# A change to a kernel

A Trainium2 kernel in raw Bass. Each change is traced through the code before it is run; then its result is given, and at the end why.

## The inputs

From the reference program:

~~~python
D_MODEL = 1024
BATCH = 1
SEQ = 512
DEPTH = 2
GRID_W = 64
CTX_LEN = 256
HEAD_DIM = 128
A_Q_HEADS = 4
A_KV_HEADS = 2
B_Q_HEADS = 4
B_KV_HEADS = 2
A_GROUP = A_Q_HEADS // A_KV_HEADS
B_GROUP = B_Q_HEADS // B_KV_HEADS
A_QW = A_Q_HEADS * HEAD_DIM
A_KVW = A_KV_HEADS * HEAD_DIM
B_QW = B_Q_HEADS * HEAD_DIM
B_KVW = B_KV_HEADS * HEAD_DIM
ATTN_SECTIONS = (A_QW, A_KVW, A_KVW, B_QW, B_KVW, B_KVW)
ATTN_IN = A_QW + 2 * A_KVW + B_QW + 2 * B_KVW
ATTN_MIX = A_QW + B_QW
ATTN_SCALE = HEAD_DIM ** -0.5
Q_BLOCK = 128
WINDOW = 128
ROPE_THETA = 10000.0
ROPE_AXIS_DIM = HEAD_DIM // 2
GLA_HEADS = 4
GLA_KEY_DIM = D_MODEL // 2
GLA_VAL_DIM = D_MODEL
GLA_DK = GLA_KEY_DIM // GLA_HEADS
GLA_DV = GLA_VAL_DIM // GLA_HEADS
GLA_IN = 2 * GLA_KEY_DIM + 2 * GLA_VAL_DIM
GLA_GATE_RANK = 16
GLA_GATE_NORM = 16.0
GLA_CHUNK = 64
D_FF = 2816
CONV_W = 3
N_ATTN_LAYERS = (DEPTH + 1) // 2
N_GLA_LAYERS = DEPTH // 2
DEEPNORM_ALPHA = (2 * DEPTH) ** 0.25
EPS = 1e-6
def setup_inputs(seed: int = 0) -> dict:
    key = jax.random.key(seed)
    ks = jax.random.split(key, 23)
    def nrm(k, shape, scale):
        return jax.random.normal(k, shape, jnp.float32) * scale
    d, f = D_MODEL, D_FF
    na, ng = N_ATTN_LAYERS, N_GLA_LAYERS
    return {
        'x': nrm(ks[0], (BATCH, SEQ, d), 1.0),
        'c': nrm(ks[1], (BATCH, d), 1.0),
        'ctx': nrm(ks[2], (BATCH, CTX_LEN, d), 1.0),
        'c_ctx': nrm(ks[3], (d,), 1.0),
        'ada_w': nrm(ks[4], (DEPTH, d, 6 * d), 0.5 * d ** -0.5),
        'ada_b': nrm(ks[5], (DEPTH, 6 * d), 0.01),
        'ln_g': 1.0 + nrm(ks[6], (DEPTH, 2, d), 0.02),
        'ln_b': nrm(ks[7], (DEPTH, 2, d), 0.02),
        'ffn_w_up': nrm(ks[8], (DEPTH, d, 2 * f), d ** -0.5),
        'ffn_conv_w': nrm(ks[9], (DEPTH, CONV_W, 2 * f), CONV_W ** -0.5),
        'ffn_conv_b': nrm(ks[10], (DEPTH, 2 * f), 0.01),
        'ffn_w_down': nrm(ks[11], (DEPTH, f, d), DEEPNORM_BETA * f ** -0.5),
        'attn_w_in': nrm(ks[12], (na, d, ATTN_IN), d ** -0.5),
        'attn_q_norm': 1.0 + nrm(ks[13], (na, HEAD_DIM), 0.02),
        'attn_k_norm': 1.0 + nrm(ks[14], (na, HEAD_DIM), 0.02),
        'attn_sink': nrm(ks[15], (na, B_Q_HEADS), 0.5),
        'attn_w_out': nrm(ks[16], (na, ATTN_MIX, d), DEEPNORM_BETA * ATTN_MIX ** -0.5),
        'gla_w_in': nrm(ks[17], (ng, d, GLA_IN), d ** -0.5),
        'gla_w_a1': nrm(ks[18], (ng, 2, d, GLA_GATE_RANK), d ** -0.5),
        'gla_w_a2': nrm(ks[19], (ng, 2, GLA_GATE_RANK, GLA_KEY_DIM), GLA_GATE_RANK ** -0.5),
        'gla_b_a': 1.0 + nrm(ks[20], (ng, 2, GLA_KEY_DIM), 0.5),
        'gla_head_norm': 1.0 + nrm(ks[21], (ng, GLA_DV), 0.02),
        'gla_w_out': nrm(ks[22], (ng, GLA_VAL_DIM, d), DEEPNORM_BETA * GLA_VAL_DIM ** -0.5),
    }
def setup_inputs(seed=0):
    import zlib
    import numpy as np
    out = dict(_drawn_inputs(seed))
    spreads = {}
    factors = {'ctx': 4.134,
     'c_ctx': 3.07,
     'ada_b': 8.0,
     'ffn_conv_b': 25.443,
     'attn_q_norm': 8.0,
     'attn_k_norm': 8.0,
     'attn_sink': 64.0,
     'gla_w_a1': 3.751,
     'gla_w_a2': 3.864,
     'gla_b_a': 3.005,
     'gla_head_norm': 46.752}
    for name, (base, spread) in spreads.items():
        noise = np.random.default_rng([zlib.crc32(name.encode()), seed]).standard_normal(out[name].shape)
        drawn = base * np.exp(spread * noise) if base else spread * noise
        out[name] = jnp.asarray(drawn.astype(out[name].dtype))
    for name, factor in factors.items():
        out[name] = (out[name] * factor).astype(out[name].dtype)
    return out
~~~

## The kernel

This version passes the check below. Parts that the changes do not touch are left out, as marked.

~~~python
from contextlib import ExitStack, nullcontext
import concourse.bass as bass
from concourse import mybir
FP32 = mybir.dt.float32
FP32R = mybir.dt.float32r
ALU = mybir.AluOpType
ACT = mybir.ActivationFunctionType
AX = mybir.AxisListType
P = 128
D_MODEL = 1024
KT = D_MODEL // P
LAT = 512
CTX = 256
TOK = LAT + CTX
GRID_W = 64
HEAD_DIM = 128
# ... lines 17 to 20 left out
FT = D_FF // P
FF_GROUPS = (8, 8, 6)
CONV_W = 3
GLA_HEADS = 4
# ... lines 25 to 53 left out
VEC = {}
# ... lines 55 to 61 left out
        self.engine, self.sem, self.n, self.extra = engine, sem, 0, 0
# ... lines 63 to 66 left out
    def wait(self, value=None):
# ... lines 68 to 73 left out
def trunk(nc, x_in, vec_in, rep_in, slabs_in, first_in, ada_in, rope_in, band_in, eye_in, a2_in, level_in, out):
    ctx = ExitStack()
    with ctx:
        top = [(nc.sbuf_base + 31) // 32 * 32]
        def place(name, shape, dtype=FP32, at=None):
            size = 4
            for n in shape:
                size *= n
            where = top[0] if at is None else at
            if at is None:
                top[0] += (size + 31) // 32 * 32
            return nc.alloc_sbuf_tensor_at(name, [P, *shape], dtype, offset=where)
        h_res = place("h_res", [KT, TOK])
        x_at = top[0]
        x_hi = place("x_hi", [KT, TOK], FP32R)
        x_lo = place("x_lo", [KT, TOK], FP32R)
        hid_at = top[0]
        hid_hi = place("hid_hi", [KT, TOK], FP32R)
        hid_lo = place("hid_lo", [KT, TOK], FP32R)
        raw_at = top[0]
        raw = [place(f"raw{j}", [KT * P]) for j in range(4)]
        w_hi = [place(f"w_hi{j}", [KT * P], FP32R) for j in range(2)]
        w_lo = [place(f"w_lo{j}", [KT * P], FP32R) for j in range(2)]
        ada_at = top[0]
        ada_w = [place(f"ada_w{j}", [2, KT * P]) for j in range(2)]
        ada_w += [nc.alloc_sbuf_tensor_at(f"ada_w{j + 2}", [P, 2, KT * P], FP32, offset=hid_at + 8 * KT * P * j)
                  for j in range(6)]
        vec = place("vec", [N_VEC])
        mods = place("mods", [2, ADA_TILES, 2])
        cond = place("cond", [KT, 2])
        cond_rep_at = top[0]
# ... lines 105 to 111 stand in the diff
        place("chunk_sums", [4 * GLA_HEADS * 6 + 16])
        fused = place("fused", [2, KT, 2])
        small = place("small", [4, 6])
        free_at = top[0]
        assert free_at < nc.sbuf_usable_end
        def scratch(at, *shapes, dtype=FP32):
            got = []
            for name, shape in shapes:
                size = 4
                for n in shape:
                    size *= n
                got.append(nc.alloc_sbuf_tensor_at(name, [P, *shape], dtype, offset=at))
                at += (size + 31) // 32 * 32
            assert at <= nc.sbuf_usable_end, (shapes, at, nc.sbuf_usable_end)
            return got, at
        [qkv], _ = scratch(hid_at, ("qkv", [N_ATTN_IN, TOK]))
        [rope, square_a, rope_c, rope_s, junk_a, band], _ = scratch(
            free_at, ("rope", [2, LAT]), ("square_a", [3, TOK]), ("rope_c", [2, LAT]), ("rope_s", [2, LAT]),
            ("junk_a", [KT * P]), ("band", [3 * P]))
        [v_tok, row, head_r, probs, probs_t], _ = scratch(
            free_at, ("v_tok", [TOK // P, 4 * P]), ("row", [8, 8]), ("head_r", [6, TOK // P]), ("probs", [2, TOK]),
            ("probs_t", [2, TOK]))
        [junk_o], _ = scratch(free_at + 4 * 4 * TOK, ("junk_o", [KT * P]))
        [sum1, sum2, tmp, acc_g, acc_v, hid_f, sq_t], _ = scratch(
            free_at, ("sum1", [TOK]), ("sum2", [TOK]), ("tmp", [2, TOK]), ("acc_g", [TOK]), ("acc_v", [TOK]),
            ("hid_f", [TOK]), ("sq_t", [2, TOK]))
        [mod_t], _ = scratch(free_at + 2 * 4 * TOK, ("mod_t", [4, TOK]))
        [junk_f], _ = scratch(free_at + 7 * 4 * TOK, ("junk_f", [KT * P]))
        [gla_v, cum], _ = scratch(hid_at, ("gla_v", [TOK // P, 8 * P]), ("cum", [2, GLA_HEADS, TOK]))
        [a2, restart], _ = scratch(ada_at, ("a2", [2, GLA_HEADS * P]), ("restart", [TOK]))
        [gla_g], _ = scratch(ada_at, ("gla_g", [KT, LAT]))
        [gla_k, gla_q], gla_at = scratch(free_at, ("gla_k", [GLA_HEADS, TOK]), ("gla_q", [GLA_HEADS, LAT]))
        [soft], _ = scratch(gla_at, ("soft", [2, TOK]))
        [clipped, low], _ = scratch(cond_rep_at, ("clipped", [TOK]), ("low", [TOK]))
        [v_turn], _ = scratch(gla_at, ("v_turn", [2, TOK]))
        [k_out], k_out_end = scratch(cond_rep_at, ("k_out", [TOK]))
        level = nc.alloc_sbuf_tensor_at("level", [P, GLA_LEVELS, P], mybir.dt.uint8, offset=k_out_end)
        [q_in0], q_in_end = scratch(k_out_end + GLA_LEVELS * P, ("q_in0", [LAT]))
        assert q_in_end <= cond_rep_at + 8 * KT * P
        [q_in1, o_buf], _ = scratch(gla_at, ("q_in1", [LAT]), ("o_buf", [2, LAT]))
        q_in = [q_in0, q_in1]
        sides2 = nc.alloc_sbuf_tensor_at("sides2", [P, 2, LAT], FP32, offset=raw_at + 3 * 4 * KT * P)
        k_tok = nc.alloc_sbuf_tensor_at("k_tok", [P, 5, P], FP32, offset=raw_at)
# ... lines 155 to 162 stand in the diff
                 "hid_ready", "act_seq", "dve_seq", "pool_seq", "out_done", "ssq_done", "squared", "normed",
                 "roped", "rope_p", "v_turned", "v_copied", "score_done", "shift_done", "exp_done",
                 "probs_done", "turned", "turn_copied", "pv_done", "pv_copied", "o_hi", "residual", "summed",
# ... lines 166 to 169 left out
                 "k_copied", "s_prod", "s_done", "decay_done", "o_done", "o_sq", "o_ssq", "o_spread",
                 "o_r_copied", "o_std", "o_rms", "o_scaled", "o_gated", "o_hi_done", "o_ready", "exp_sink",
                 "var_done", "std2", "less_mean", "mean_done", "rms_done", "spread", "r_done", "squared_h",
                 "added", "sink_done", "key_r"]
        sem = {n: ctx.enter_context(nc.semaphore(n)) for n in names}
# ... lines 175 to 189 left out
        def col(name, k=0, n=1):
            return vec[:, bass.ds(VEC[name] + k, n)]
# ... lines 192 to 199 left out
            return pm[2 + tile % 4 // 2][:, 512 * (tile % 2):512 * (tile % 2) + 2]
        def spread_r(a, b):
            return pm[2][:, a:b]
# ... lines 203 to 209 stand in the diff
            return pm[0][:, 512 * (n % 2):512 * (n % 2) + LAT]
        def segments(b, z, h, src=None):
            m = 1 << b
            v = (cum[:, z, h, 0:LAT] if src is None else src).rearrange("p (n t) -> p n t", t=2 * m)
            mid = m - 1 if z == 0 else m
            return v[:, :, 0:m], v[:, :, m:2 * m], v[:, :, mid:mid + 1].to_broadcast([P, LAT // (2 * m), m])
# ... lines 216 to 218 left out
        def _(sp):
# ... lines 220 to 254 left out
            sp.dma_start(eye[:, :], eye_in).then_inc(sem["const_in"], 16)
# ... lines 256 to 312 left out
        def _(pe):
# ... lines 314 to 349 left out
            def spread(dst, per_token):
                return pe.matmul(dst, per_token.to_broadcast([P, P]), eye[:, :], start=True, stop=True)
            def stats(c, tokens=TOK):
# ... lines 353 to 358 left out
                last.then_inc(sem["stat_done"], 1)
                for j, ready, where in ((0, sem["mean_done"], spread_m), (2, sem["r_done"], spread_r)):
                    pe.wait_ge(ready, c + 1)
# ... lines 362 to 368 stand in the diff
                    last = pe.matmul(pm[c][:, a:a + 512], ones[0:1, 0:1].to_broadcast([1, P]), cond_rep[0:1, c, a:a + 512],
                                     start=True, stop=True)
# ... lines 371 to 388 left out
            def head_squares(h):
                pe.wait_ge(sem["squared"], h + 1)
                for t in range(TOK // P):
                    last = pe.matmul(pm[3][:, 6 * h + t:6 * h + t + 1], square(h)[:, t * P:(t + 1) * P], ones[:, 0:1],
# ... lines 393 to 531 left out
            with pe.Fori(0, 2) as i:
                def turn_v(u):
                    pe.wait_ge(sem["psum_free"], S_GLA_V + u + 1 + 4 * i)
                    pe.wait_ge(sem["v_copied"], TOK // P + u - 1 + 4 * i)
                    for t in range(TOK // P):
                        last = pe.transpose(pm[2 + u % 2][:, t * P:(t + 1) * P], v_turn[:, u % 2, t * P:(t + 1) * P],
                                            eye[:, :])
# ... lines 539 to 549 left out
            def turn_keys(q):
                pe.wait_ge(sem["k_done"], q + 1)
                if q >= 1:
# ... lines 553 to 565 stand in the diff
                last.then_inc(sem["s_prod"], 1)
            def gram(h, lv):
                n = LEVELS * h + lv
# ... lines 569 to 580 left out
            def head_output(h, pieces=range(4)):
                if 0 in pieces:
                    pe.wait_ge(sem["level_used"], LEVELS * (h + 1))
# ... lines 584 to 590 stand in the diff
                    for c in (2 * (piece % 2), 2 * (piece % 2) + 1):
                        dst = pm[3][:, 512 * vt + c * P:512 * vt + (c + 1) * P]
                        cs = slice(c * P, (c + 1) * P)
                        pe.matmul(dst, gla_v[:, c, v0:v0 + P], pairs[:, h % 2, cs], start=True, stop=False)
                        pe.matmul(dst, state(0, c)[:, vt * P:(vt + 1) * P], q_in[0][:, cs], start=False, stop=False)
# ... lines 596 to 609 stand in the diff
                    gram(h, b + 1)
                    if b == 0:
                        turn_keys(2 * h)
                    if h >= 1 and b in (1, 2):
                        head_output(h - 1, (2 * b - 2, 2 * b - 1))
                    if b == 2:
                        chunk_states(2 * h)
# ... lines 617 to 623 stand in the diff
                        gram(h + 1, 0)
# ... lines 625 to 631 stand in the diff
                slab(S_GLA_OUT, 0, u, o_hi2, o_lo2, LAT)
            stats(2, LAT)
            ffn(S_FFN1, 1, LAT)
            stats(3, LAT)
        @block.scalar
        def _(act):
            order = Order(act, sem["act_seq"])
            def split(s, slot):
                act.wait_ge(raw_in[slot % 4], 16 * (s // 4 + 1) if isinstance(s, int) else s)
                act.activation(w_hi[slot % 2][:, :], raw[slot % 4][:, :], ACT.Copy).then_inc(sem["split_hi"], 1)
            def step(base, i, u, evacuate, first=False):
# ... lines 643 to 647 left out
                if not (isinstance(s, int) and s + 2 >= N_SLABS):
                    act.wait_ge(raw_in[nxt % 4], 16 * (nxt // 4 + 1) + 16 * i)
                    act.activation(w_hi[nxt % 2][:, :], raw[nxt % 4][:, :], ACT.Copy).then_inc(sem["split_hi"], 1)
# ... lines 651 to 653 left out
            act.activation(cond[:, :, :].rearrange("p a b -> p (a b)"), col("cond", 0, 2 * KT), ACT.Silu).then_inc(
# ... lines 655 to 660 left out
            def modulate(n, first, tokens, scale, shift):
                act.wait_ge(sem["x_ready"], first + n - 3)
                for c, (a, b) in enumerate(HALVES if tokens == TOK else HALVES[:1]):
                    last = act.activation(mod_t[:, n % 4, a:b], h_res[:, n, a:b], ACT.Identity,
                                          bias=shift[:, n, c:c + 1], scale=scale[:, n, c:c + 1])
                last.then_inc(sem["mod_f"], 1)
            def high_part(n, first, tokens):
                act.wait_ge(sem["mod_f"], first + n + 1)
                act.activation(x_hi[:, n, 0:tokens], mod_t[:, n % 4, 0:tokens], ACT.Copy).then_inc(sem["x_hi_done"], 1)
            for n in range(KT):
# ... lines 671 to 674 left out
                for c, (a, b) in enumerate(HALVES):
                    last = act.activation(mod_t[:, n % 4, a:b], h_res[:, n, a:b], ACT.Identity,
                                          bias=mods[:, 0, SH1 + n, c:c + 1], scale=mods[:, 0, SC1 + n, c:c + 1])
                last.then_inc(sem["mod_f"], 1)
                high_part(n, 0, TOK)
            def copy_qkv(s, i, u, src):
                act.activation(qkv[:, s, :], src[:, 0:TOK], ACT.Copy).then_inc(sem["psum_free"], 1)
# ... lines 682 to 686 left out
            act.activation(head_r[:, :, :].rearrange("p a b -> p (a b)"), pm[3][:, 0:36], ACT.Sqrt, bias=col("eps"),
                           scale=1.0 / HEAD_DIM).then_inc(sem["std_done"], 1)
            for t in range(TOK // P):
                act.wait_ge(sem["v_turned"], t + 1)
                act.activation(v_tok[:, t, :], pm[t % 2][:, 0:4 * P], ACT.Copy).then_inc(sem["v_copied"], 1)
            def copy_turned(n):
                width = len(UNITS[n]["tiles"]) * P
                act.wait_ge(sem["turned"], n + 1)
                act.activation(probs_t[:, n % 2, 0:width], pm[n % 3][:, 0:width], ACT.Copy).then_inc(sem["turn_copied"], 1)
            def out_hi(n):
                u = UNITS[n]
                act.wait_ge(sem["pv_done"], n + 1)
                act.activation(x_hi[:, u["out"], u["q0"]:u["q0"] + P], weighed(n), ACT.Copy).then_inc(
                    sem["o_hi"], 1)
            def exponentiate(n):
# ... lines 702 to 707 left out
                act.activation(probs[:, n % 2, 0:width], pm[n % 3][:, 0:width], ACT.Exp, bias=r[:, 1:2],
                               scale=unit_scale(u), accum_out=r[:, 2:3]).then_inc(sem["exp_done"], 1)
                if u["sink"] is not None:
                    act.activation(r[:, 3:4], col("sink", u["sink"]), ACT.Exp, bias=r[:, 1:2], scale=-1.0).then_inc(
# ... lines 712 to 722 left out
            def residual_phase(base, layer, part, tokens, norm=None):
                act.wait_ge(sem["ada_taken"], 12 if base == S_ATTN_OUT else 24 * (layer + 1))
                def evacuate(s, i, u, src):
# ... lines 726 to 730 left out
                    for c, (a, b) in enumerate(halves):
                        last = act.activation(tmp[:, u % 2, a:b], src[:, a:b], ACT.Copy,
                                              scale=mods[:, layer, bass.ds(part + n, 1), c])
# ... lines 734 to 748 left out
            def norm_phase(c, tokens):
                act.wait_ge(sem["var_done"], c + 1)
                n = tokens // P
                act.activation(small[:, 2, 0:n], small[:, 1, 0:n], ACT.Sqrt, bias=col("eps")).then_inc(sem["std2"], 1)
                if c == 3:
                    for n in range(KT):
                        act.wait_ge(sem["centred"], KT * c + n + 1)
                        act.activation(h_res[:, n, 0:tokens], h_res[:, n, 0:tokens], ACT.Identity, bias=col("ln_b", KT * c + n),
                                       scale=col("ln_g", KT * c + n)).then_inc(sem["h_ready"], 1)
# ... lines 758 to 766 left out
            def ffn(base, layer, tokens):
                s0 = base
                done = FT * layer
                for g, tiles in enumerate(FF_GROUPS):
                    with act.Fori(0, tiles // 2) as i:
                        for u in range(4):
                            def evacuate(s, i, u, src):
# ... lines 774 to 778 left out
                                act.activation(acc[:, 0:tokens], src[:, 0:tokens], ACT.Identity,
                                               bias=vec[:, bass.ds(VEC["conv_b"] + 2 * FT * layer + tile, 1)],
                                               scale=vec[:, bass.ds(VEC["conv_w"] + 2 * FT * (CONV_W * layer + 1) + tile, 1)]
                                               ).then_inc(sem["lin_done"], 1)
                                if u % 2 == 1:
# ... lines 784 to 787 left out
                                    act.activation(hid_hi[:, bass.ds(2 * i + u // 2, 1), 0:tokens],
                                                   hid_f[:, 0:tokens].rearrange("p (a b) -> p a b", a=1), ACT.Copy).then_inc(sem["hid_split"], 1)
# ... lines 790 to 796 left out
            def take_low(s, i, u, src):
                act.activation(low[0:2 * GLA_RANK, :], src[0:2 * GLA_RANK, 0:TOK], ACT.Copy).then_inc(sem["psum_free"], 1)
                act.wait_ge(sem["psum_free"], s + 1)
                act.sem_inc(sem["low_done"], 1)
            def take_key(s, i, u, src):
                act.activation(gla_k[:, u - 1, :], src[:, 0:TOK], ACT.Copy).then_inc(sem["psum_free"], 1)
            def softplus(h):
                both_ways = (2 * h, 2 * h + 1)
                for j in both_ways:
# ... lines 806 to 808 left out
                    act.activation(soft[:, j % 2, :], pm[2 + j % 2][:, 0:TOK], ACT.Abs, bias=col("b_a", j)).then_inc(
# ... lines 810 to 814 left out
                for j in both_ways:
                    act.activation(soft[:, j % 2, :], soft[:, j % 2, :], ACT.Ln, bias=1.0).then_inc(sem["log_done"], 1)
            def take_query(s, i, u, src):
                act.activation(gla_q[:, u - 1 - GLA_HEADS, :], src[:, 0:LAT], ACT.Copy, scale=P ** -0.5).then_inc(sem["psum_free"], 1)
# ... lines 819 to 824 left out
            with act.Fori(0, 2) as i:
                def take_value(s, i, u, src):
                    act.wait_ge(sem["v_turned"], TOK // P + u - 1 + 4 * i)
                    act.activation(v_turn[:, u % 2, :], src[:, 0:TOK], ACT.Copy).then_inc(sem["psum_free"], 1)
                def copy_value(u):
                    act.wait_ge(sem["v_turned"], TOK // P + u + 1 + 4 * i)
                    act.activation(gla_v[:, :, bass.ds(4 * P * i + u * P, P)],
                                   pm[2 + u % 2][:, 0:TOK].rearrange("p (a b) -> p a b", b=P), ACT.Copy).then_inc(
# ... lines 833 to 845 left out
            act.activation(decay[:, :, :, :].rearrange("p a b c -> p (a b c)"),
                           chunk_sum[:, :, :, :].rearrange("p a b c -> p (a b c)"), ACT.Exp, scale=INV).then_inc(
                sem["decay_done"], 1)
            act.wait_ge(sem["decay_done"], 1)
            act.activation(chunk_sum[:, :, :, :].rearrange("p a b c -> p (a b c)"),
                           chunk_sum[:, :, :, :].rearrange("p a b c -> p (a b c)"), ACT.Copy, scale=INV).then_inc(
# ... lines 852 to 854 left out
            def key_decay(q):
# ... lines 856 to 858 left out
                if q % 2 == 0:
                    for c in SCAN[0]:
                        cs = slice(c * P, (c + 1) * P)
                        last = act.activation(k_out[:, cs], cum[:, 0, h, cs], ACT.Exp, bias=chunk_sum[:, 0, h, c:c + 1], scale=-INV)
                else:
                    last = act.activation(k_out[:, P:TOK], cum[:, 1, h, P:TOK], ACT.Exp, scale=INV)
                last.then_inc(sem["k_exp"], 1)
            def copy_keys(q):
                act.wait_ge(sem["k_turned"], q + 1)
                if q == 0:
# ... lines 869 to 876 stand in the diff
                act.activation(q_in[0][:, :], cum[:, 0, h, 0:LAT], ACT.Exp, scale=INV)
                for c in range(4):
                    cs = slice(c * P, (c + 1) * P)
                    last = act.activation(q_in[1][:, cs], cum[:, 1, h, cs], ACT.Exp, bias=chunk_sum[:, 1, h, c:c + 1], scale=-INV)
                last.then_inc(sem["q_exp"], 1)
            def diagonal(h):
# ... lines 883 to 886 left out
                if h >= 2:
                    act.wait_ge(sem["o_done"], h - 1)
                act.activation(pairs[:, h % 2, :], level_bank(n), ACT.Copy, scale=2.0).then_inc(sem["level_used"], 1)
            def square_output(h):
                act.wait_ge(sem["o_done"], h + 1)
                if h >= 1:
                    act.wait_ge(sem["o_ready"], 2 * h)
                for vt in range(2):
                    act.activation(o_buf[:, vt, :], pm[3][:, 512 * vt:512 * (vt + 1)], ACT.Square).then_inc(sem["o_sq"], 1)
# ... lines 896 to 906 stand in the diff
                    return
                act.wait_ge(sem["diff_done"], m + 1)
                act.activation(sides(m)[:, :, :], sides(m)[:, :, :], ACT.Exp, scale=INV).then_inc(sem["fade_done"], 1)
            def block_copy(h, b):
# ... lines 911 to 913 left out
                for p0 in range(0, P, m):
                    f0 = p0 ^ m
                    last = act.activation(chunks(pairs[p0:p0 + m, h % 2, :])[:, :, f0:f0 + m],
                                          chunks(level_bank(n)[p0:p0 + m, :])[:, :, f0:f0 + m], ACT.Copy)
# ... lines 918 to 921 left out
            for h in range(GLA_HEADS):
                for b in range(GLA_LEVELS):
# ... lines 924 to 936 left out
                            key_decay(2 * h + 2)
                    if h >= 1 and b == 5:
# ... lines 939 to 946 stand in the diff
            residual_phase(S_GLA_OUT, 1, G1, LAT, norm=2)
            norm_phase(2, LAT)
# ... lines 949 to 951 left out
        def _(dve):
# ... lines 953 to 957 left out
            def step(base, i, u, evacuate=None, first=False):
# ... lines 959 to 962 left out
                    rest(s + 2, base + u + 2)
                if evacuate is not None and not first:
# ... lines 965 to 971 stand in the diff
                    w = weights[:, half, :]
                    if half == 1:
                        order.wait(junk_written)
                    junk_written = order.mark(dve.tensor_tensor_reduce(
                        junk[:, :], w, cond_rep[:, 0, :], 1.0, 0.0, ALU.mult, ALU.add, to[:, half, 0:1]))
                    last = dve.tensor_tensor_reduce(w, w, cond_rep[:, 1, :], 1.0, 0.0, ALU.mult, ALU.add, to[:, half, 1:2])
                order.mark(last)
                order.wait()
            def take_pair(tile, src):
                got = mods[:, :, :, :].rearrange("p l n c -> p (l n) c")[:, bass.ds(tile, 2), :]
                bias = col("ada_b", tile, 2).unsqueeze(2).to_broadcast([P, 2, 2])
                dve.tensor_tensor(got, src, bias, ALU.add).then_inc(
# ... lines 984 to 989 left out
            dve.tensor_scalar(col("sink", 0, N_HEADS), col("sink", 0, N_HEADS), -1.0, None, ALU.mult).then_inc(
                sem["sink_done"], 1)
            dve.wait_ge(sem["rep_done"], 2)
            def first_scale(m, half):
# ... lines 994 to 998 left out
                order.mark(dve.tensor_tensor_reduce(junk_a[:, :], w, cond_rep[:, 0, :], 1.0, 0.0, ALU.mult, ALU.add,
# ... lines 1000 to 1025 left out
            def rotate(h):
# ... lines 1027 to 1031 left out
                if h < 6:
# ... lines 1033 to 1037 left out
                    dve.scalar_tensor_tensor(rope_c[:, b, :], z, g, rope[:, 0, :], ALU.mult, ALU.mult).then_inc(
# ... lines 1039 to 1041 left out
                else:
                    dve.tensor_tensor(rope_s[0:64, b, :], z[64:128, :], rope[64:128, 1, :], ALU.mult)
                    dve.tensor_tensor(rope_s[64:128, b, :], z[0:64, :], rope[0:64, 1, :], ALU.mult)
                    dve.tensor_tensor(rope_c[:, b, :], z, rope[:, 0, :], ALU.mult).then_inc(sem["rope_p"], 1)
# ... lines 1046 to 1059 left out
            dve.tensor_scalar(head_r[:, 0:N_HEADS, :], head_r[:, 0:N_HEADS, :], ATTN_SCALE, None, ALU.mult).then_inc(
                sem["rms_done"], 1)
            for h in range(N_KV):
# ... lines 1063 to 1066 left out
                dve.tensor_tensor(k, k, pm[2 + h][:, 0:TOK], ALU.mult).then_inc(sem["normed"], 1)
# ... lines 1068 to 1073 left out
            def shift(n):
# ... lines 1075 to 1080 left out
                if u["sink"] is None:
                    dve.tensor_scalar(r[:, 1:2], r[:, 0:1], unit_scale(u), -1.0, ALU.mult, ALU.mult).then_inc(
                        sem["shift_done"], 1)
                else:
                    dve.tensor_scalar(r[:, 1:2], r[:, 0:1], -ATTN_SCALE, col("sink", u["sink"]), ALU.mult, ALU.min).then_inc(
                        sem["shift_done"], 1)
            def normalise(n):
# ... lines 1088 to 1099 left out
                dve.tensor_scalar(probs[:, n % 2, 0:width], probs[:, n % 2, 0:width], r[:, 6:7], None,
                                  ALU.mult).then_inc(sem["probs_done"], 1)
# ... lines 1102 to 1114 left out
            def residual_phase(base, tokens, scale, norm=None, beside=None, per=0):
# ... lines 1116 to 1119 left out
                def evacuate(s, i, u, src):
                    n = 4 * i + u
                    dve.wait_ge(sem["psum_free"], s + 1)
                    dve.scalar_tensor_tensor(tile_of(n, tokens), tile_of(n, tokens), scale,
                                             tmp[:, u % 2 if not isinstance(n, int) else n % 2, 0:tokens],
                                             ALU.mult, ALU.add).then_inc(sem["residual"], 1)
# ... lines 1126 to 1150 left out
            def fuse(c):
                g, b = col("ln_g", KT * c, KT), col("ln_b", KT * c, KT)
                layer, scale, shift_ = ((0, SC2, SH2), (1, SC1, SH1), (1, SC2, SH2))[c]
# ... lines 1154 to 1163 left out
            def norm_phase(c, tokens):
# ... lines 1165 to 1167 left out
                dve.tensor_copy(small[:, 0, 0:n], pm[2][:, 0:n]).then_inc(sem["mean_done"], 1)
# ... lines 1169 to 1171 left out
                dve.tensor_tensor(small[:, 1, 0:n], pm[2][:, 6:6 + n], small[:, 1, 0:n], ALU.subtract).then_inc(
                    sem["var_done"], 1)
                dve.wait_ge(sem["std2"], c + 1)
                dve.reciprocal(small[:, 2, 0:n], small[:, 2, 0:n]).then_inc(sem["r_done"], 1)
                dve.wait_ge(sem["spread"], 2 * c + 1)
                for n in range(KT + 2):
# ... lines 1178 to 1180 left out
                    if n == 2:
                        dve.wait_ge(sem["spread"], 2 * c + 2)
                    if n >= 2:
                        dve.wait_ge(sem["less_mean"], KT * c + n - 1)
                        dve.tensor_tensor(h_res[:, n - 2, 0:tokens], h_res[:, n - 2, 0:tokens], spread_r(0, tokens),
                                          ALU.mult).then_inc(sem["centred"], 1)
                if c == 3:
                    return
                for n in range(KT):
                    dve.wait_ge(sem["mod_f"], KT * (c + 1) + n + 1)
                    dve.wait_ge(sem["centred"], KT * c + n + 1)
                    dve.tensor_scalar(h_res[:, n, 0:tokens], h_res[:, n, 0:tokens], g[:, n:n + 1], b[:, n:n + 1],
                                      ALU.mult, ALU.add).then_inc(sem["h_ready"], 1)
# ... lines 1194 to 1196 left out
            def ffn(base, layer, tokens):
                s0 = base
                done = FT * layer
                for g, tiles in enumerate(FF_GROUPS):
# ... lines 1201 to 1206 left out
                    with nullcontext(0) if unrolled else dve.Fori(0, tiles // 2) as i0:
                      for i in range(tiles // 2) if unrolled else (i0,):
                        if not unrolled:
                            order.enter(i, 4 + per)
                        for u in range(4):
                            def evacuate(s, i, u, src):
# ... lines 1213 to 1229 left out
                                if u % 2 == 1:
                                    dve.wait_ge(sem["psum_free"], s + 1)
                                    dve.wait_ge(sem["silu_done"], pair + 1)
                                    dve.tensor_tensor(hid_f[:, 0:tokens], acc_g[:, 0:tokens], acc_v[:, 0:tokens],
                                                      ALU.mult).then_inc(sem["acc_free"], 1)
# ... lines 1235 to 1291 left out
            def level_diff(m):
# ... lines 1293 to 1297 left out
                for z in range(2):
                    left, right, mid = segments(b, z, h)
                    to_left, _, _ = segments(b, z, h, sides(m)[:, z, :])
                    _, to_right, _ = segments(b, z, h, sides(m)[:, 1 - z, :])
# ... lines 1302 to 1304 left out
            def level_sides(m):
# ... lines 1306 to 1309 left out
                dve.tensor_tensor(sides(m)[:, 0, :], sides(m)[:, 0, :], gla_k[:, h, 0:LAT], ALU.mult)
                dve.tensor_tensor(sides(m)[:, 1, :], sides(m)[:, 1, :], gla_q[:, h, :], ALU.mult).then_inc(
                    sem["sides_done"], 1)
            def scan(q):
                h, z = q // 2, q % 2
                dve.wait_ge(sem["s_prod"], q + 1)
                if h >= 1:
                    dve.wait_ge(sem["o_done"], h)
                for j in range(5):
                    n = 5 * q + j
                    dst, src = state(z, STATE[z][j]), state_sum(j)
                    if j == 0:
                        dve.tensor_copy(dst, src).then_inc(sem["s_done"], 1)
                    else:
                        dve.wait_ge(sem["s_done"], n)
                        c = SCAN[z][j]
                        dve.scalar_tensor_tensor(dst, state(z, STATE[z][j - 1]), decay[:, z, h, c:c + 1], src,
# ... lines 1327 to 1338 stand in the diff
                    dve.tensor_tensor(o_lo2[:, 2 * h + vt, :], o_buf[:, vt, :], o_hi2[:, 2 * h + vt, :].bitcast(FP32),
                                      ALU.subtract).then_inc(sem["o_ready"], 1)
            def fade_keys(q):
                dve.wait_ge(sem["k_exp"], q + 1)
                for a, b in ((0, 3 * P), (LAT, TOK)) if q % 2 == 0 else ((P, TOK),):
                    last = dve.tensor_tensor(k_out[:, a:b], k_out[:, a:b], gla_k[:, q // 2, a:b], ALU.mult)
                last.then_inc(sem["k_done"], 1)
            def fade_queries(h):
                dve.wait_ge(sem["q_exp"], h + 1)
# ... lines 1348 to 1358 stand in the diff
            fade_keys(0)
            for h in range(GLA_HEADS):
                for b in range(GLA_LEVELS):
# ... lines 1362 to 1365 left out
                    if b < BLOCK_LEVEL:
                        dve.wait_ge(sem["gram_done"], n + 1)
                        dve.wait_ge(sem["level_used"], n)
# ... lines 1369 to 1375 stand in the diff
                    if b == 3:
                        scan(2 * h)
                    if b == 4:
                        fade_queries(h)
                    if b == 5:
# ... lines 1381 to 1396 stand in the diff
            norm_phase(2, LAT)
            ffn(S_FFN1, 1, LAT)
            norm_phase(3, LAT)
        @block.gpsimd
        def _(pool):
# ... lines 1402 to 1407 left out
            for s in range(N_ATTN_IN):
                if s < 6:
# ... lines 1410 to 1412 left out
                    pool.tensor_tensor(square(s), qkv[:, s, :], qkv[:, s, :], ALU.mult).then_inc(sem["squared"], 1)
# ... lines 1414 to 1427 left out
            pool.wait_ge(sem["o_ready"], KT)
# ... lines 1429 to 1432 left out
def _units():
    heads = [("b", h) for h in range(N_HEADS)] + [("a", h) for h in range(N_HEADS)]
    for group, h in heads:
        kv = h // (N_HEADS // N_KV)
        for q0 in (0, P, LAT, 2 * P, 3 * P, LAT + P):
# ... lines 1438 to 1446 left out
            spans, at = [], 0
            for a, b in keys:
                while a < b:
                    n = min(b - a, 512 - at % 512)
                    spans.append((at, a, a + n))
                    at, a = at + n, a + n
# ... lines 1453 to 1504 left out
        _columns(gla_b_a), _columns(gla_head_norm), np.full((P, 1), EPS, np.float32)], axis=1)
# ... lines 1506 to 1532 left out
~~~

## The check

Each version is built for the chip and then run in the instruction-level simulator with its race detector on. The run must end, and the outputs must be finite and agree with the reference within bounds. A version can fail by a data race, a semaphore race, a deadlock, NaN or inf, wrong values, a read of memory that it has not written, or a refusal by the build. The simulator fills memory that was never written with NaN and refuses most reads of bytes that still belong to an earlier tile. The race detector takes semaphore waits and drains, with what follows from them, as order. Queue order serves between TensorE's matmuls and transposes, except in the row-tile case below; on another engine it does not order a compute instruction's write after an earlier compute instruction's read, whatever the distance. It also counts as data races, when nothing orders them, two engines on one PSUM bank and 32-partition quadrant, reads included; two matmuls from different row tiles of one tiling mode into one bank and quadrant; and two Pool instructions in which different Q7 cores both read or both write the same 16 partitions, the cores being counted from each operand's start partition. A wait on an engine's compute instruction covers its earlier compute instructions. Most reads of SBUF or PSUM bytes last written under another tensor's name are refused, padding included.

## Change 1, to the kernel above

~~~diff
--- before.py
+++ after.py
@@ -105,7 +105,6 @@
         cond_rep = place("cond_rep", [2, KT * P])
         mean_w = place("mean_w", [1])
         ones = place("ones", [1])
-        rms_w = place("rms_w", [1])
         ada_raw = place("ada_raw", [2, 2, 2])
         eye = place("eye", [P])
         sums_at = top[0]
@@ -155,8 +154,8 @@
         [level_f], _ = scratch(gla_at, ("level_f", [GLA_LEVELS, P]))
         [chunk_sum, decay], _ = scratch(sums_at, ("chunk_sum", [2, GLA_HEADS, 6]), ("decay", [2, GLA_HEADS, 6]))
         [o_hi2, o_lo2], at = scratch(x_at, ("o_hi2", [KT, LAT]), ("o_lo2", [KT, LAT]), dtype=FP32R)
-        [pairs, sides0, sides1, o_r], _ = scratch(
-            at, ("pairs", [2, LAT]), ("sides0", [2, LAT]), ("sides1", [2, LAT]), ("o_r", [LAT]))
+        [pairs, sides0, sides1, o_g], _ = scratch(
+            at, ("pairs", [2, LAT]), ("sides0", [2, LAT]), ("sides1", [2, LAT]), ("o_g", [2, LAT]))
         pm = [ctx.enter_context(nc.psum_tensor(f"pm{j}", [P, 1024], FP32)) for j in range(4)]
         names = ["split_hi", "split_lo", "slab_done", "psum_free", "ada_done", "ada_taken", "rep_in", "rep_done", "rep_spread",
                  "vec_in", "const_in", "cond_done", "ones_done", "x_ready",
@@ -203,7 +202,11 @@
         def spread_m(a, b):
             return pm[3][:, a:b]
         def state_sum(j):
-            return (pm[1][:, 256 * j:256 * (j + 1)] if j < 4 else pm[2][:, TOK:TOK + 256])
+            return (pm[1][:, 256 * j:256 * (j + 1)] if j < 4 else pm[2][:, 0:256])
+        def turned_key(j):
+            return pm[2][:, j * P:(j + 1) * P] if j < 4 else pm[1][:, 0:P]
+        def head_bank(a, b):
+            return pm[2][:, LAT + a:LAT + b]
         def sides(m):
             return (sides0, sides1, sides2)[m % 3]
         def level_bank(n):
@@ -362,7 +365,7 @@
                     for t in range(tokens // P):
                         last = spread(where(t * P, (t + 1) * P), small[:, j, t:t + 1])
                     last.then_inc(sem["spread"], 1)
-            pe.wait_ge(sem["ones_done"], 3)
+            pe.wait_ge(sem["ones_done"], 2)
             pe.wait_ge(sem["rep_in"], 16)
             for c in range(2):
                 for a in (0, 512):
@@ -553,13 +556,11 @@
                     pe.wait_ge(sem["k_copied"], q)
                     pe.wait_ge(sem["s_done"], 5 * q)
                 for j, c in enumerate(SCAN[q % 2]):
-                    last = pe.transpose(pm[2][:, j * P:(j + 1) * P], k_out[:, c * P:(c + 1) * P], eye[:, :])
+                    last = pe.transpose(turned_key(j), k_out[:, c * P:(c + 1) * P], eye[:, :])
                 last.then_inc(sem["k_turned"], 1)
             def chunk_states(q):
                 h = q // 2
                 pe.wait_ge(sem["k_copied"], q + 1)
-                if h >= 1:
-                    pe.wait_ge(sem["o_std"], h if q % 2 == 1 else h - 1)
                 for j, c in enumerate(SCAN[q % 2]):
                     last = pe.matmul(state_sum(j), k_tok[:, j, :], gla_v[:, c, 2 * h * P:2 * (h + 1) * P],
                                      start=True, stop=True)
@@ -584,7 +585,8 @@
                     pe.wait_ge(sem["q_done"], h + 1)
                     pe.wait_ge(sem["s_done"], 10 * (h + 1))
                     if h >= 1:
-                        pe.wait_ge(sem["o_scaled"], 2 * h)
+                        pe.wait_ge(sem["o_sq"], 2 * h)
+                        pe.wait_ge(sem["o_gated"], 2 * h)
                 for piece in pieces:
                     vt = piece // 2
                     v0 = (2 * h + vt) * P
@@ -596,14 +598,20 @@
                         last = pe.matmul(dst, state(1, c)[:, vt * P:(vt + 1) * P], q_in[1][:, cs], start=False, stop=True)
                 if 3 in pieces:
                     last.then_inc(sem["o_done"], 1)
-            def head_mean(h):
+            def head_sums(h):
                 pe.wait_ge(sem["o_sq"], 2 * (h + 1))
-                if h + 1 < GLA_HEADS:
-                    pe.wait_ge(sem["s_done"], 5 * (2 * h + 3))
-                for vt in range(2):
-                    last = pe.matmul(pm[1][:, 512:1024], rms_w[:, 0:1].to_broadcast([P, P]), o_buf[:, vt, :],
-                                     start=(vt == 0), stop=(vt == 1))
+                if h >= 1:
+                    pe.wait_ge(sem["o_scaled"], 2 * h)
+                for tt in range(LAT // P):
+                    for vt in range(2):
+                        last = pe.matmul(head_bank(tt, tt + 1), o_buf[:, vt, tt * P:(tt + 1) * P], ones[:, 0:1],
+                                         start=(vt == 0), stop=(vt == 1))
                 last.then_inc(sem["o_ssq"], 1)
+            def head_spread(h):
+                pe.wait_ge(sem["o_rms"], h + 1)
+                for tt in range(LAT // P):
+                    last = spread(head_bank(tt * P, (tt + 1) * P), small[:, 3, tt:tt + 1])
+                last.then_inc(sem["o_spread"], 1)
             gram(0, 0)
             for h in range(GLA_HEADS):
                 for b in range(GLA_LEVELS):
@@ -617,7 +625,9 @@
                     if b == 3:
                         turn_keys(2 * h + 1)
                     if h >= 1 and b == 4:
-                        head_mean(h - 1)
+                        head_sums(h - 1)
+                    if h >= 1 and b == 6:
+                        head_spread(h - 1)
                     if b == 5:
                         chunk_states(2 * h + 1)
                     if b == 6 and h + 1 < GLA_HEADS:
@@ -625,7 +635,9 @@
             head_output(GLA_HEADS - 1)
             def last_head(k):
                 if k == 2:
-                    head_mean(GLA_HEADS - 1)
+                    head_sums(GLA_HEADS - 1)
+                if k == 6:
+                    head_spread(GLA_HEADS - 1)
             first_slabs(S_GLA_OUT, o_hi2, o_lo2, LAT, [(k, sem["o_ready"], k + 1) for k in range(KT)],
                         before=last_head)
             for u in range(2, KT):
@@ -869,8 +881,8 @@
                     act.wait_ge(sem["split_lo"], S_GLA_OUT)
                 else:
                     act.wait_ge(sem["s_prod"], q)
-                act.activation(k_tok[:, :, :], pm[2][:, 0:5 * P].rearrange("p (a b) -> p a b", b=P), ACT.Copy).then_inc(
-                    sem["k_copied"], 1)
+                act.activation(k_tok[:, 0:4, :], pm[2][:, 0:4 * P].rearrange("p (a b) -> p a b", b=P), ACT.Copy)
+                act.activation(k_tok[:, 4, :], turned_key(4), ACT.Copy).then_inc(sem["k_copied"], 1)
             def query_decay(h):
                 if h >= 1:
                     act.wait_ge(sem["o_done"], h)
@@ -896,11 +908,12 @@
             def output_std(h):
                 act.wait_ge(sem["o_ssq"], h + 1)
                 if h >= 1:
-                    act.wait_ge(sem["o_scaled"], 2 * h)
-                act.activation(o_r[:, :], pm[1][:, 512:1024], ACT.Sqrt, bias=col("eps")).then_inc(sem["o_std"], 1)
+                    act.wait_ge(sem["o_rms"], h)
+                act.activation(small[:, 2, 0:4], head_bank(0, 4), ACT.Sqrt, bias=col("eps"), scale=1.0 / (2 * P)).then_inc(
+                    sem["o_std"], 1)
             def finish_head(h):
                 for vt in range(2):
-                    act.wait_ge(sem["o_gated"], 2 * h + vt + 1)
+                    act.wait_ge(sem["o_scaled"], 2 * h + vt + 1)
                     act.activation(o_hi2[:, 2 * h + vt, :], o_buf[:, vt, :], ACT.Copy).then_inc(sem["o_hi_done"], 1)
             def level_decay(m):
                 if m >= GLA_HEADS * GLA_LEVELS:
@@ -939,8 +952,9 @@
                         output_std(h - 1)
                     if b >= BLOCK_LEVEL:
                         block_copy(h, b)
-                    if h >= 1 and b == 6:
-                        finish_head(h - 1)
+                    if h >= 2 and b == 0:
+                        finish_head(h - 2)
+            finish_head(GLA_HEADS - 2)
             square_output(GLA_HEADS - 1)
             output_std(GLA_HEADS - 1)
             finish_head(GLA_HEADS - 1)
@@ -965,7 +979,6 @@
                     evacuate(s, i, u, pm[(base + u) % 2])
             dve.memset(mean_w[:, :], 1.0 / D_MODEL).then_inc(sem["ones_done"], 1)
             dve.memset(ones[:, :], 1.0).then_inc(sem["ones_done"], 1)
-            dve.memset(rms_w[:, :], 1.0 / (2 * P)).then_inc(sem["ones_done"], 1)
             dve.memset(acc_g[:, 0:1], 0.0).then_inc(sem["acc_free"], 1)
             def row_dots(weights, to, junk):
                 for half in range(2):
@@ -1327,12 +1340,22 @@
                                                  ALU.mult, ALU.add).then_inc(sem["s_done"], 1)
             def output_rms(h):
                 dve.wait_ge(sem["o_std"], h + 1)
-                dve.reciprocal(o_r[:, :], o_r[:, :]).then_inc(sem["o_rms"], 1)
+                if h >= 1:
+                    dve.wait_ge(sem["o_spread"], h)
+                dve.reciprocal(small[:, 3, 0:4], small[:, 2, 0:4]).then_inc(sem["o_rms"], 1)
+            def gate_output(h):
+                if h >= 1:
+                    dve.wait_ge(sem["o_scaled"], 2 * h)
+                for vt in range(2):
+                    dve.wait_ge(sem["o_sq"], 2 * h + vt + 1)
+                    dve.scalar_tensor_tensor(o_g[:, vt, :], pm[3][:, 512 * vt:512 * (vt + 1)], col("head_norm", vt),
+                                             gla_g[:, 2 * h + vt, :], ALU.mult, ALU.mult).then_inc(sem["o_gated"], 1)
             def scale_output(h):
-                dve.wait_ge(sem["o_rms"], h + 1)
+                dve.wait_ge(sem["o_spread"], h + 1)
                 for vt in range(2):
-                    dve.scalar_tensor_tensor(o_buf[:, vt, :], pm[3][:, 512 * vt:512 * (vt + 1)], col("head_norm", vt),
-                                             o_r[:, :], ALU.mult, ALU.mult).then_inc(sem["o_scaled"], 1)
+                    dve.wait_ge(sem["o_gated"], 2 * h + vt + 1)
+                    dve.tensor_tensor(o_buf[:, vt, :], o_g[:, vt, :], head_bank(0, LAT), ALU.mult).then_inc(
+                        sem["o_scaled"], 1)
             def output_low(h):
                 for vt in range(2):
                     dve.wait_ge(sem["o_hi_done"], 2 * h + vt + 1)
@@ -1348,11 +1371,6 @@
                 for z in range(2):
                     last = dve.tensor_tensor(q_in[z][:, :], q_in[z][:, :], gla_q[:, h, :], ALU.mult)
                 last.then_inc(sem["q_done"], 1)
-            def gate_output(h):
-                for vt in range(2):
-                    dve.wait_ge(sem["o_scaled"], 2 * h + vt + 1)
-                    dve.tensor_tensor(o_buf[:, vt, :], o_buf[:, vt, :], gla_g[:, 2 * h + vt, :], ALU.mult).then_inc(
-                        sem["o_gated"], 1)
             for m in range(2):
                 level_diff(m)
             level_sides(0)
@@ -1369,7 +1387,7 @@
                         dve.copy_predicated(chunks(pairs[:, h % 2, :]),
                                             level[:, b, :].unsqueeze(1).to_broadcast([P, 4, P]),
                                             chunks(level_bank(n))).then_inc(sem["level_used"], 1)
-                    if h >= 2 and b == 0:
+                    if h >= 2 and b == 1:
                         output_low(h - 2)
                     if b == 2:
                         fade_keys(2 * h + 1)
@@ -1381,16 +1399,16 @@
                         if h + 1 < GLA_HEADS:
                             fade_keys(2 * h + 2)
                         if h >= 1:
+                            gate_output(h - 1)
                             output_rms(h - 1)
+                    if b == 6:
+                        scan(2 * h + 1)
+                        if h >= 1:
                             scale_output(h - 1)
-                    if b == 6:
-                        if h >= 1:
-                            gate_output(h - 1)
-                        scan(2 * h + 1)
             output_low(GLA_HEADS - 2)
+            gate_output(GLA_HEADS - 1)
             output_rms(GLA_HEADS - 1)
             scale_output(GLA_HEADS - 1)
-            gate_output(GLA_HEADS - 1)
             output_low(GLA_HEADS - 1)
             fuse(2)
             residual_phase(S_GLA_OUT, LAT, ALPHA, norm=2)
~~~

### Trace

1. Hunks in order.
- `rms_w` is dropped from SBUF.
- `o_r [LAT]` becomes `o_g [2, LAT]` at the end of the x region.
- `state_sum(4)` moves to pm[2][0:256]. Keys 0-3 turn into pm[2][0:512] and key 4 into pm[1][0:128]. `head_bank` is pm[2][512:1024].
- The `ones_done` wait goes 3 to 2. `turn_keys` uses `turned_key`. `chunk_states` loses its `o_std` wait.
- `head_output` waits `o_sq` and `o_gated`. `head_mean` becomes `head_sums` plus `head_spread`, at b == 4 and 6, and k == 2 and 6 for the last head.
- ACT: `copy_keys` is two copies, `output_std` writes small[:, 2, 0:4], `finish_head` waits `o_scaled` and moves to b == 0 of two heads later.
- DVE: the third memset is gone, the reciprocal goes to small[:, 3], gate comes before scale, `output_low` moves to b == 1, and scan(2h+1) precedes scale.

2. Space for `o_g`. x_hi and x_lo take 2 * 8 * 768 * 4 = 49152 bytes. o_hi2 and o_lo2 take 32768, pairs 4096, sides0 4096, sides1 4096, so `o_g` starts at 45056 and ends at 49152. Does it touch `gla_v` at hid_at? It ends exactly there. The bytes were x_lo's, read by PE. `gate_output` waits `o_sq`, behind `o_done`, behind all earlier PE work. Closed.

3. `ones_done` now gets two increments, from mean_w and ones, and the printed wait asks for 2. `ones` is memset by DVE under its own name, and `head_squares` already reads it. No other printed line names `rms_w` or `o_r`.

4. Keys and states, banks numbered 2 (pm[1] low), 3, 4 (pm[2] low), 5. Can `turn_keys(q)` overwrite a state sum still to be read? For q = 1 it waits `s_done` 5, the fifth step of scan(0), which reads pm[2][0:256]. The earlier steps read banks 2 and 3. For q = 7 it waits 35. All DVE reads of banks 2 to 4 are finished.
For q = 0, key 4 is a new early write to bank 2, where projection slabs were evacuated. It waits `k_done` 1: fade_keys(0), behind `k_exp` 1. `key_decay` is defined after the projection loops, so its call is later on ACT than their evacuations, and a wait covers an engine's earlier instructions. DVE's earlier reads are covered by `k_done` itself. Closed.

5. `copy_keys(q)` reads banks 4 and 2 after `k_turned` q+1, which rides the last transpose. The Trainium skill's TensorE page says matmuls complete in program order, so all five are in. `k_copied` rides the second ACT copy and covers the first. `chunk_states` waits `k_copied` q+1 before writing banks 2, 3, 4 and reading `k_tok`. Rewriting `k_tok` waits `s_prod` q. Was the removed `o_std` wait needed? It protected pm[1][512:1024] from the mean, which now lives in bank 5, where no state lands.

6. `head_sums(h)`: o_buf is [dv, token] and each matmul gives 128 token sums in one column. vt 0 starts and vt 1 adds, then the next column starts. By the PSUM page of the Trainium skill a start clears bits over the whole bank, not data. Does the start for tt = 1 harm tt = 0? That group is already complete, so its data stays. The sum spans 256 values, and ACT scales by 1/(2P) = 1/256, as the old weights did, and adds eps.

7. `head_spread`: the stationary operand is the per-token value broadcast, the moving one is eye, so column n holds value n on every partition. Four column blocks fill 512. It overwrites the sums ACT reads: `o_rms` h+1 follows `o_std` h+1. DVE reads bank 5 after `o_spread` h+1. The next sums wait `o_scaled` 2h, both of the previous head's reads. Bank 5 has one engine at a time.

8. `small`. ACT writes row 2 for h >= 1 after `o_rms` h, the previous reciprocal. DVE writes row 3 after `o_spread` h, PE's previous read. Head 0 follows norm 1, whose PE reads of row 2 are covered by `o_ssq` 1. Norm 2's row 2 write waits `var_done` 3, behind DVE's last `o_rms`. Row 3 is written before PE reads it.

9. pm[3]. `gate_output` vt 0 reads bank 6 after `o_sq` 2h+1, while ACT may square bank 7: different banks. vt 1 waits 2h+2. The next `head_output` waits `o_sq` 2h and `o_gated` 2h, both readers. The gate operands are one PSUM and one SBUF tensor with a [P, 1] scalar, and the scaling is one of each, so VectorE's limit of one PSUM tensor input holds.

10. o_buf and o_g. `scale_output` overwrites squares after `o_spread` h+1, past PE's reads. It reads o_g after `o_gated` 2h+vt+1, and the next gate waits `o_scaled` 2h. ACT's next squares wait `o_ready` 2h, after both finish copies and DVE's low parts. gla_g is read one level earlier than before; if ACT wrote it, `o_sq` covers that, though the writer's lines are left out. Values: o * norm * gate * r, the same product.

11. Does the new order close a cycle? Take h = 2. PE b == 4 sums head 1, waiting `o_sq` 4 and `o_scaled` 2 (DVE, h = 1, b == 6). ACT b == 5 takes the root. DVE b == 5 gates, then the reciprocal gives `o_rms` 2. PE b == 6 issues gram(2, 7), then spread(1). DVE b == 6 runs scan(5), fed by PE b == 5, then scale(1), fed by that spread. Neither needs a later DVE step. ACT h = 3, b == 0 finishes head 1 from `o_scaled` 4, and DVE h = 3, b == 1 makes its low parts from `o_hi_done` 4. square_output(2) needs `o_ready` 4; it can only follow PE's output pieces at b == 1, 2, and the printed waits let DVE's b == 1 go first. Its exact place is left out.
First trip: for h = 0 all head steps are guarded. At h = 1, DVE b == 5 and 6 handle head 0 with no earlier-head waits.

12. Tail. ACT finishes head 2 on `o_scaled` 6, already given at h = 3, b == 6. DVE output_low(2) gives `o_ready` 6, square_output(3) passes, then gate(3), `o_sq` 8, and PE head_sums(3) at k == 2. head_spread(3) sits at k == 6, and `o_ready` 7 depends on it. Does the hook run before that k's wait? The body of `first_slabs` is left out; the argument is called `before`. If so, k = 0..5 need only `o_ready` 6, which heads 0-2 give. Output slabs use pm[0] and pm[1], so bank 5 is free, and `s_done` 40 in head_output(3) clears pm[1]. Finish heads cover 0, 1 in the loop and 2, 3 after it, each once and in order.

13. Weighing. No printed line gives a race, cycle or wrong product. The riskiest new access is PE's write of key 4 into bank 2, closed by `pe.wait_ge(sem["s_done"], 5 * q)` and, for q = 0, by `k_done` 1. The remaining doubt is the unprinted hook order at k == 6. The forecast is a pass.

Verdict before the run: it passes the check (chance of passing: 87 in 100).

### Result

The version passed the check.

## Why change 1 passed

A near version failed with a data race:

~~~text
PsumBankConflict: PSUM bank conflict (core 0): DVE READ(pm3) and the earlier Activation READ(pm3) both use PSUM bank 6, partitions 0-31, and nothing orders them: the earlier instruction is Activation instruction #746 and engine DVE is only synchronized with Activation instructions through #745.
Prior Instruction I-8902 : ACT Activation wait:S[o_ready]>=6 out=[dt.float32@o_buf_118_set:[[1024, 128], [1, 512]]] in=[dt.float32@pm3_set:[[1024, 128], [1, 512]], 0, 1, 0] func=ActivationFunctionType.Square  update:S[o_sq]++1
[cut]
~~~

From that version to this one:

~~~diff
--- before.py
+++ after.py
@@ -1345,8 +1345,8 @@
                 dve.reciprocal(small[:, 3, 0:4], small[:, 2, 0:4]).then_inc(sem["o_rms"], 1)
             def gate_output(h):
-                dve.wait_ge(sem["o_done"], h + 1)
                 if h >= 1:
                     dve.wait_ge(sem["o_scaled"], 2 * h)
                 for vt in range(2):
+                    dve.wait_ge(sem["o_sq"], 2 * h + vt + 1)
                     dve.scalar_tensor_tensor(o_g[:, vt, :], pm[3][:, 512 * vt:512 * (vt + 1)], col("head_norm", vt),
                                              gla_g[:, 2 * h + vt, :], ALU.mult, ALU.mult).then_inc(sem["o_gated"], 1)
~~~

The easiest place to break is DVE's read of `pm[3]`, which the change moves ahead of the root. Before, `scale_output` read it after `o_rms`, hence after ACT's `o_std` and so after both squares on ACT. Now `gate_output` reads it without waiting for `o_std` or `o_rms`, so it needs its own wait for the squares.

In place of the `o_sq` wait the near version had only `dve.wait_ge(sem["o_done"], h + 1)`, a PE increment that ACT's `square_output` waits for as well. In the last head nothing ordered the two readers. The message names ACT's Square of `pm3` with `S[o_ready]>=6`, which is `2 * h` for h = 3, in bank 6, so vt = 0. The DVE read is likely the gate of head 3, vt = 0.

Here `dve.wait_ge(sem["o_sq"], 2 * h + vt + 1)` sits before each read: 7 for bank 6 and 8 for bank 7 in the last head. While DVE reads bank 6, ACT can square only bank 7. `o_sq` follows `o_done`, so PE's writes are covered too. PE's next `head_output` waits for both readers, `o_sq` and `o_gated` at `2 * h`.

The rule, from the check and the message, is that two engines on one bank and quadrant need an order, reads included. The Trainium skill's PSUM page says the same of the chip and reports wrong data from colliding reads; the near version on a chip is not run.

The trace in hindsight. The forecast was right. Step 9 decided it: it gives bank 6 to DVE after `o_sq` 2h+1 while ACT may be in bank 7, and vt 1 waits 2h+2. One clause is false: step 5 says that the removed `o_std` wait protected `pm[1][512:1024]` from the mean, while it kept the state sums from overwriting the mean there before ACT had read it. Its conclusion, that the wait is no longer needed, holds. Step 13 ranked the key 4 write into bank 2 as riskiest, while the near version broke at the `pm[3]` reads that step 9 had closed. The `before` hook order at k == 6 (step 12) and the place of `square_output` (step 11) rested on left-out lines; the pass settles that neither deadlocks. Step 4's ACT order for the first `key_decay`, and step 10's writer of `gla_g`, also rested on left-out lines; the run reported no race there.

To carry over. When a PSUM read is moved earlier on one engine, check that it still waits for the other engine's read of the same bank and quadrant, and not only for the matmul that filled it.
